# A change to a kernel

A Trainium2 kernel in raw Bass. Each change is traced through the code before it is run; then its result is given, and at the end why.

## The inputs

From the reference program:

~~~python
D_MODEL = 1024
BATCH = 1
SEQ = 512
DEPTH = 2
CHUNK = 64
D_FF = 2816
FFN_RES = 0.5
D_CONV = D_MODEL // 2
CONV_A_WIDTH = 31
N_HEADS_B = 8
HEAD_DIM = 64
D_ATTN = N_HEADS_B * HEAD_DIM
Q_BLOCK = 128
CONV_C_WIDTH = 3
D_SHORT = D_MODEL
N_EVEN = (DEPTH + 1) // 2
N_ODD = DEPTH // 2
D_IN_EVEN = 2 * D_CONV + 3 * D_ATTN + N_HEADS_B
D_IN_ODD = 3 * D_SHORT
EPS = 1e-6
kernel_name = "hybrid_conformer_fox_shortconv_trunk"
_drawn_inputs = setup_inputs
def setup_inputs(seed: int = 0) -> dict:
    key = jax.random.key(seed)
    ks = iter(jax.random.split(key, 32))
    f32 = jnp.float32
    def nrm(shape, fan_in):
        return jax.random.normal(next(ks), shape, f32) * (fan_in ** -0.5)
    def gain(shape):
        return 1.0 + 0.02 * jax.random.normal(next(ks), shape, f32)
    return {
        "x": jax.random.normal(next(ks), (BATCH, SEQ, D_MODEL), f32),
        "ffn1_norm": gain((DEPTH, D_MODEL)),
        "ffn1_w_gate": nrm((DEPTH, D_MODEL, D_FF), D_MODEL),
        "ffn1_w_up": nrm((DEPTH, D_MODEL, D_FF), D_MODEL),
        "ffn1_w_down": nrm((DEPTH, D_FF, D_MODEL), D_FF),
        "mix_norm": gain((DEPTH, D_MODEL)),
        "ffn2_norm": gain((DEPTH, D_MODEL)),
        "ffn2_w_gate": nrm((DEPTH, D_MODEL, D_FF), D_MODEL),
        "ffn2_w_up": nrm((DEPTH, D_MODEL, D_FF), D_MODEL),
        "ffn2_w_down": nrm((DEPTH, D_FF, D_MODEL), D_FF),
        "ev_w_in": nrm((N_EVEN, D_MODEL, D_IN_EVEN), D_MODEL),
        "ev_b_f": jax.random.uniform(next(ks), (N_EVEN, N_HEADS_B), f32, 1.0, 5.0),
        "ev_conv_w": nrm((N_EVEN, CONV_A_WIDTH, D_CONV), CONV_A_WIDTH),
        "ev_conv_b": 0.01 * jax.random.normal(next(ks), (N_EVEN, D_CONV), f32),
        "ev_conv_norm": gain((N_EVEN, D_CONV)),
        "ev_q_norm": gain((N_EVEN, HEAD_DIM)),
        "ev_k_norm": gain((N_EVEN, HEAD_DIM)),
        "ev_w_out": nrm((N_EVEN, D_CONV + D_ATTN, D_MODEL), D_CONV + D_ATTN),
        "od_w_in": nrm((N_ODD, D_MODEL, D_IN_ODD), D_MODEL),
        "od_conv_w": nrm((N_ODD, CONV_C_WIDTH, D_SHORT), CONV_C_WIDTH),
        "od_w_out": nrm((N_ODD, D_SHORT, D_MODEL), D_SHORT),
    }
def setup_inputs(seed=0):
    import zlib
    import numpy as np
    out = dict(_drawn_inputs(seed))
    spreads = {}
    factors = {'ffn1_norm': 3.495,
     'ffn2_norm': 4.824,
     'ev_conv_b': 5.274,
     'ev_conv_norm': 4.657,
     'ev_q_norm': 8.0,
     'ev_k_norm': 8.0}
    for name, (base, spread) in spreads.items():
        noise = np.random.default_rng([zlib.crc32(name.encode()), seed]).standard_normal(out[name].shape)
        drawn = base * np.exp(spread * noise) if base else spread * noise
        out[name] = __import__('jax').numpy.asarray(drawn.astype(out[name].dtype))
    for name, factor in factors.items():
        out[name] = (out[name] * factor).astype(out[name].dtype)
    return out
~~~

## The kernel

This version passes the check below. Parts that the changes do not touch are left out, as marked.

~~~python
import math
from contextlib import ExitStack
import concourse.bass as bass
from concourse import mybir
P = 128
# ... lines 6 to 11 stand in the diff
        self.groups = units // 4
        self.norm = more.get("norm")
        self.next_norm = more.get("next_norm")
        self.gate = more.get("gate")
        self.source = more.get("source")
        self.weights = more.get("weights")
        self.factor = more.get("factor", 1.0)
        self.next = None
def plan(phases):
    unit = pair = gate_act = h = 0
    for n, ph in enumerate(phases):
        ph.unit0, ph.pair0, ph.act0, ph.h0, ph.pair_end = unit, pair, gate_act, h, pair
# ... lines 24 to 28 left out
            if ph.gate == "silu":
                h += ph.units // 2
        if n:
# ... lines 32 to 38 stand in the diff
    FF = t_in["ffn1_w_gate"].shape[2]
    CONV = t_in["ev_conv_w"].shape[2]
    TAPS = t_in["ev_conv_w"].shape[1]
    TAPS_C = t_in["od_conv_w"].shape[1]
    HEADS = t_in["ev_b_f"].shape[1]
    HD = t_in["ev_q_norm"].shape[1]
    ATT = HEADS * HD
    KD, KF, TB = D // P, FF // P, S // P
    CB, AB = CONV // P, ATT // P
    HALF = KF // 2
    QK = 2 * AB
# ... lines 50 to 58 left out
    phases = plan(
# ... lines 60 to 73 left out
    base = -(-nc.sbuf_base // 64) * 64
    end = [base]
    def room(nbytes):
        at = end[0]
        end[0] += -(-nbytes // 32) * 32
        return at
    def at(name, shape, dt, offset):
        return nc.alloc_sbuf_tensor_at(name, shape, dt, offset=offset)
    def own(name, shape, dt=f32):
        return at(name, shape, dt, room(4 * math.prod(shape[1:])))
    ROW = 4 * S
# ... lines 85 to 89 left out
    h_hi, h_lo = at("h_hi", [P, KF, S], f32r, H), at("h_lo", [P, KF, S], f32r, H + KF * ROW)
    raw = own("raw", [P, 4, SLOT])
    w_hi, w_lo = own("w_hi", [P, 2, SLOT], f32r), own("w_lo", [P, 2, SLOT], f32r)
    rstd = own("rstd", [P, S])
    GATE, ACTED, SCALED, HID = room(2 * ROW), room(2 * ROW), room(ROW), room(ROW)
    gate = at("gate", [P, 2, S], f32, GATE)
# ... lines 96 to 107 stand in the diff
    V_CB, V_CN, V_OD = GAINS, GAINS + CB, GAINS + 2 * CB
    V_Q = V_OD + TAPS_C * KD
    NVEC = V_Q + 2
    vec = own("vec", [P, NVEC])
    conv_w = own("conv_w", [P, TAPS * CB])
    qk_gain = own("qk_gain", [P, 2])
# ... lines 114 to 128 left out
    VAT = H + 4 * AB * ROW
    v = at("v", [P, TB, ATT], f32, VAT)
    wf_hi, wf_lo = at("wf_hi", [P, KD, P], f32r, VAT), at("wf_lo", [P, KD, P], f32r, VAT + KD * P * 4)
    CAT = VAT + 2 * TB * ATT * 4
    cat_hi, cat_lo = at("cat_hi", [P, KD, S], f32r, CAT), at("cat_lo", [P, KD, S], f32r, CAT + KD * ROW)
    conv = at("conv", [P, CB, S], f32, CAT)
    qk_raw = at("qk_raw", [P, QK, S], f32, CAT + KD * ROW)
    AIN = CAT + 2 * KD * ROW
    a_in = at("a_in", [P, CB, S], f32, AIN)
# ... lines 138 to 143 left out
    NORM_AT = H + (AB + 2) * ROW
    h_rough = at("h_rough", [2 * HEADS, S], f32, NORM_AT)
    h_mean, h_log = (at(name, [2 * HEADS, S], f32, H + (2 * AB + 2 + n) * ROW)
                      for n, name in enumerate(("h_mean", "h_log")))
    head_rstd = [at(f"head_rstd{n}", [2 * HEADS, S], f32, H + (4 * AB - 2 + n) * ROW)
                 for n in range(2)]
# ... lines 150 to 161 stand in the diff
    pt = [[at(f"pt{par}{c}", [P, HALF_ROWS[c], WIDE], f32, PT[par] + c * TB * WIDE * 4)
           for c in range(2)] for par in range(2)]
    NPR = 8
    PROBS_B = PT[1] + sum(HALF_ROWS) * WIDE * 4
    assert PROBS_B + NPR // 2 * ROW <= XG + 2 * KD * ROW
    probs_a, probs_b = (at(name, [P, NPR // 2, S], f32, off)
                        for name, off in (("probs_a", CAT + KD * ROW), ("probs_b", PROBS_B)))
    y_hi, y_lo = at("y_hi", [P, KD, S], f32r, H), at("y_lo", [P, KD, S], f32r, H + KD * ROW)
    c_in = at("c_in", [P, KD, S], f32, H + 2 * KD * ROW)
    c_out = at("c_out", [P, KD, S], f32, H + 3 * KD * ROW)
    fin = at("fin", [P, 2, S], f32, XG)
    out_rows = at("out_rows", [P, 2, TB, P], f32, XG + 2 * ROW)
    assert end[0] <= nc.sbuf_top, (end[0], nc.sbuf_top)
    DVE_TILES, ACT_TILES = [0, 2], [1, 3]
# ... lines 176 to 188 stand in the diff
    INV_AT, TURN_AT, PT_AT, PV_AT, OUT_AT = 1, 2, 3, 5, 8
    STEPS = TB * (AB - 1) + OUT_AT + 1
    LAST_IN_BANK = 7
# ... lines 192 to 201 left out
    A_SQ, A_SUM = [4, 5, 7, 13], PAIRS
# ... lines 203 to 207 left out
    def raws(ap):
        return ap.bitcast(f32)
    with ExitStack() as ctx:
        bank = [ctx.enter_context(nc.psum_tensor(f"bank{i}", [P, S], f32)) for i in range(BANKS)]
        def sem(name):
            return ctx.enter_context(nc.semaphore(name))
        x_arrived = [sem(f"x_arrived{i}") for i in range(4)]
        first_arrived, first_turned, first_ready = sem("first_arrived"), sem("first_turned"), sem("first_ready")
        tap_made, tap_added = sem("tap_made"), sem("tap_added")
        vec_arrived, conv_arrived, wf_arrived = sem("vec_arrived"), sem("conv_arrived"), sem("wf_arrived")
        w_arrived = [sem(f"w_arrived{i}") for i in range(4)]
        consts_ready, sel_ready, vec_turned, vec_ready = (
            sem("consts_ready"), sem("sel_ready"), sem("vec_turned"), sem("vec_ready"))
        qgain_ready, mask_cleared, identr_ready = (
            sem("qgain_ready"), sem("mask_cleared"), sem("identr_ready"))
        whi_ready, wlo_ready, unit_done = sem("whi_ready"), sem("wlo_ready"), sem("unit_done")
# ... lines 224 to 229 stand in the diff
        gate_scaled, gate_acted, gate_ready, pair_out = (
            sem("gate_scaled"), sem("gate_acted"), sem("gate_ready"), sem("pair_out"))
        hhi_ready, hlo_ready = sem("hhi_ready"), sem("hlo_ready")
# ... lines 233 to 242 left out
        radd_step = sem("radd_step")
        fan_ready, rsel_ready, rsel_step = sem("fan_ready"), sem("rsel_ready"), sem("rsel_step")
# ... lines 245 to 249 left out
        scores_done, max_ready, exp_done = sem("scores_done"), sem("max_ready"), sem("exp_done")
        probs_turned, pt_ready, pv_done = sem("probs_turned"), sem("pt_ready"), sem("pv_done")
        ohi_ready, olo_ready = sem("ohi_ready"), sem("olo_ready")
        conv_done, a_sq, a_added, a_sum = sem("conv_done"), sem("a_sq"), sem("a_added"), sem("a_sum")
# ... lines 254 to 265 left out
        def unit_view(ph, tensor, slot, at_=0):
# ... lines 267 to 273 left out
        def _(sp):
            def load(ph, g, u):
                if isinstance(ph.weights, tuple) and ph.kind == "pair":
                    gw, gc, uw, uc = ph.weights
                    src, c0 = (gw, gc) if u % 2 == 0 else (uw, uc)
                    rows = src.rearrange("(k p) n -> p k n", p=P)
                    src = rows[:, :, bass.ds(c0 + (g * 2 + u // 2) * P, P)]
                elif ph.kind == "resid" and ph.row_tiles == HALF:
                    rows = ph.weights.rearrange("(k p) n -> p k n", p=P)
# ... lines 283 to 290 left out
                else:
                    ww, c0 = ph.weights if isinstance(ph.weights, tuple) else (ph.weights, 0)
# ... lines 293 to 300 left out
            def load_vectors():
# ... lines 302 to 320 left out
                for r in range(0, P, P // 4):
                    sp.dma_start(b_f[r:r + HEADS, :], t_in["ev_b_f"].rearrange("o h -> h o")).then_inc(wf_arrived, 16)
# ... lines 323 to 344 left out
        def _(pool):
            pool.memset(ident[:, :], 0.0).then_inc(consts_ready, 1)
            pool.memset(ones[:, :], 1.0).then_inc(consts_ready, 1)
            pool.memset(sq_sum[:, :], 0.0).then_inc(sq_cleared, 1)
# ... lines 349 to 355 left out
            pool.affine_select(out=ident[:, :], in_=ident[:, :], compare_op=ALU.not_equal, fill=1.0, base=0,
                               pattern=[[-1, P]], channel_multiplier=1).then_inc(consts_ready, 1)
            pool.memset(head_sel[:, :, :], 0.0).then_inc(sel_ready, 1)
            pool.wait_ge(sel_ready, 1)
            for t in range(QK):
                for half in range(2):
# ... lines 362 to 370 stand in the diff
                    pool.wait_ge(ssq_done, norm)
                    pool.memset(sq_sum[:, :], 0.0).then_inc(sq_cleared, 1)
                pool.wait_ge(sq_cleared, norm + 1)
                with pool.Fori(0, KD // 2) as g:
                    for half in range(2):
                        pool.wait_ge(sq_ready, g * 2 + (KD * norm + half + 1))
# ... lines 377 to 382 stand in the diff
                    b, shift = ACT_TILES[m // TAPS], m % TAPS
                    if shift == 0:
                        continue
                    p = m - m // TAPS - 1
# ... lines 387 to 395 stand in the diff
                def one(f, par):
                    src = gate if ph.gate == "none" else acted
                    if ph.gate == "none":
                        pool.wait_ge(gate_scaled, f + (ph.pair0 + 1))
                    else:
                        pool.wait_ge(gate_acted, f + (ph.act0 + 1))
                    if not isinstance(f, int) or ph.pair0 + f > 0:
                        pool.wait_ge(pair_out, f + ph.pair0)
                    pool.tensor_tensor(scaled[:, :], src[:, par, :], rstd[:, :], ALU.mult).then_inc(gate_ready, 1)
                one(0, 0)
                one(1, 1)
                if ph is A_GATE:
                    for f in range(2, n):
                        one(f, f % 2)
                        add_taps(ACT_TAPS_A[2 * f - 4])
                        add_taps(ACT_TAPS_A[2 * f - 3])
                else:
                    with pool.Fori(1, n // 2) as g:
                        for par in range(2):
                            one(g * 2 + par, par)
# ... lines 416 to 421 stand in the diff
                    pool.memset(raws(wf_lo[:, :, :]), 0.0).then_inc(wf_cleared, 1)
                if ph.kind == "pair":
                    gates(ph)
                if ph.kind == "single":
                    with pool.Fori(0, KD) as f:
                        pool.wait_ge(conv3_done, f + 1)
                        tile = c_out[:, bass.ds(f, 1), :]
                        pool.tensor_tensor(tile, tile, rstd[:, :].unsqueeze(1), ALU.mult).then_inc(y_gated, 1)
                if ph is A_GATE:
                    pool.wait_ge(pair_out, ph.pair0 + CB)
# ... lines 432 to 434 left out
                    for n in range(2):
                        for half in range(2):
                            view = head_fan[n][:, half::2, :].rearrange("r j (a c) -> r j a c", a=2)
                            pool.affine_select(out=view, in_=view, compare_op=ALU.not_equal, fill=1.0,
                                               base=-2 * (half * AB + n * AB // 2),
# ... lines 440 to 464 stand in the diff
                            i = 2 * (t - INV_AT) + 1
                            n = (tile_of(i)[1] + 1) * P
                            pool.wait_ge(inv_ready, t - INV_AT + 1)
# ... lines 468 to 480 stand in the diff
                if ph.kind in ("resid", "out") and ph.next_norm is not None:
                    if ph is A_OUT:
# ... lines 483 to 485 left out
        def _(act):
            act.dma_start(first_rows[:, :], t_in["ffn1_norm"].rearrange("l (k p) -> (l k) p", p=P))\
                .then_inc(first_arrived, 16)
            def split_hi(ph, g, u):
                if u >= 4 and isinstance(g, int) and g == ph.groups - 1:
                    ph, g, u = ph.next, 0, u - 4
                    if ph is None:
                        return
                n = ph.row_tiles * P
                i = ph.unit0 + u if not isinstance(g, int) else ph.unit0 + u + 4 * g
                if isinstance(g, int):
                    act.wait_ge(w_arrived[u % 4], 16 * (i // 4 + 1))
                    if ph.kind == "out" and i - ph.unit0 >= 2:
                        act.wait_ge(unit_done, i - 3)
                    elif i >= 2:
                        act.wait_ge(unit_done, i - 1)
                else:
                    act.wait_ge(w_arrived[u % 4], g * 16 + 16 * (i // 4 + 1))
                    act.wait_ge(unit_done, g * 4 + (i - 1))
                c0 = split_place(ph, u)
# ... lines 506 to 511 stand in the diff
                act.activation(xg_hi[:, one, :], x[:, one, :], ACT.Copy, scale=vec[:, bass.ds(j + GAIN_COL[norm], 1)])\
                    .then_inc(xhi_ready, 1)
                act.activation(sq[:, half:half + 1, :], x[:, one, :], ACT.Square).then_inc(sq_ready, 1)
# ... lines 515 to 521 left out
            def head_root(n):
                norm_root(qk_mean, n, h_mean[:, :], h_log[:, :], h_rough[:, :], head_rough)
                act.wait_ge(head_rough, n)
                act.activation(bank[4 + n][0:2 * HEADS, :], h_rough[:, :], ACT.Square).then_inc(qk_root, 1)
            def pair(ph):
                def group(g):
                    first = isinstance(g, int) and g == 0
                    for u in range(4):
                        f, par = g * 2 + u // 2, u // 2
                        if not (first and u in (1, 2)):
                            split_hi(ph, g, u + 2)
                        if first and u == 1:
                            split_hi(ph, g, 4)
                        if ph is A_GATE and first and u == 3:
                            act.wait_ge(wf_arrived, 16 * 5)
                            act.wait_ge(wf_cleared, 2)
# ... lines 538 to 545 stand in the diff
                            if not first:
                                act.wait_ge(gate_ready, f + (ph.pair0 - 1))
                            act.activation(acted[:, par, :], gate[:, par, :], func).then_inc(gate_acted, 1)
                        if ph is A_GATE and not first:
                            conv_taps(ACT_TAPS_A[u])
                        if u % 2 == 1 and ph.gate == "silu":
                            act.wait_ge(pair_out, f + (ph.pair0 + 1))
                            act.activation(h_hi[:, bass.ds(f, 1), :], hid[:, :], ACT.Copy).then_inc(hhi_ready, 1)
# ... lines 554 to 590 left out
            def send(j, par):
# ... lines 592 to 599 left out
                act.activation(out_rows[:, par, :, :], bank[6 + par][:, :].rearrange("p (t c) -> p t c", t=TB),
                               ACT.Copy).then_inc(out_staged, 1)
# ... lines 602 to 605 left out
            def conv_taps(n):
                for m in range(act_taps[0], min(act_taps[0] + n, TAPS * len(ACT_TILES))):
                    b, shift = ACT_TILES[m // TAPS], m % TAPS
                    k = TAPS - 1 - shift
                    wk = conv_w[:, k * CB + b:k * CB + b + 1]
                    if shift == 0:
                        act.wait_ge(pair_out, A_GATE.pair0 + b + 1)
                        act.activation(conv[:, b, :], a_in[:, b, :], ACT.Identity, scale=wk,
# ... lines 614 to 622 stand in the diff
                t = HEAD_ORDER[n]
                dst = q_hi if t < AB else k_hi
# ... lines 625 to 634 stand in the diff
                               scale=vec[:, V_CN + b:V_CN + b + 1]).then_inc(a_acted, 1)
                act.wait_ge(a_acted, b + 1)
                act.activation(cat_hi[:, b, :], a_act[b][:, :], ACT.Copy).then_inc(ahi_ready, 1)
            def attention(ph):
                for t in range(STEPS):
# ... lines 640 to 646 left out
                    if j is not None:
                        act.wait_ge(pv_done, 2 * j + 2)
                        act.activation(cat_hi[:, CB + j, :], bank[6 + j % 2][:, :], ACT.Copy).then_inc(ohi_ready, 1)
                    if 0 <= t - PT_AT < PAIRS:
                        for i in (2 * (t - PT_AT), 2 * (t - PT_AT) + 1):
                            qb, par, chunk = tile_of(i)[1], i % 2, i // 4
# ... lines 653 to 655 left out
                            c0 = qb % 2 * P
                            act.activation(pt[par][chunk % 2][:, 0:qb + 1, c0:c0 + P],
                                           bank[4 + par][:, 0:(qb + 1) * P].rearrange("p (k q) -> p k q", q=P),
                                           ACT.Copy).then_inc(pt_ready, 1)
                    if t < PAIRS:
                        for i in (2 * t, 2 * t + 1):
                            n = (tile_of(i)[1] + 1) * P
                            act.wait_ge(max_ready, i + 1)
                            if i >= NPR:
# ... lines 665 to 685 stand in the diff
            new_x(1, 1, 0)
            with act.Fori(1, KD // 2) as g:
                for half in range(2):
                    new_x(g * 2 + half, half, 0)
            split_hi(phases[0], 0, 1)
            for ph in phases:
# ... lines 692 to 695 left out
                elif ph.kind == "out":
                    merge(ph)
                elif ph.kind == "single":
                    for i in range(ph.units):
                        split_hi(ph, i // 4, i % 4 + 2)
# ... lines 701 to 706 stand in the diff
                    act.activation(qk_gain[:, 1:2], vec[:, V_Q + 1:V_Q + 2], ACT.Copy).then_inc(qgain_ready, 1)
                    for i in range(ph.units):
                        split_hi(ph, i // 4, i % 4 + 2)
                        act.wait_ge(qk_out, i + 1)
                        if i >= 4:
# ... lines 712 to 717 stand in the diff
                            act.activation(lf[3][:, :], lf[2][:, :], ACT.Ln, bias=1.0).then_inc(lf_log, 1)
                        if i == CUM_AT:
                            act.wait_ge(cum_ready, 1)
                            act.wait_ge(gate_ready, A_GATE.pair0 + CB)
                            act.activation(cum_r[:, :], cum[:, :], ACT.Copy).then_inc(cumhi_ready, 1)
# ... lines 723 to 748 left out
        def _(dve):
# ... lines 750 to 761 left out
            def split_lo(ph, g, u):
# ... lines 763 to 768 left out
                c0 = split_place(ph, u)
                dve.tensor_tensor(w_lo[:, u % 2, c0:c0 + n], raw[:, u % 4, 0:n], raws(w_hi[:, u % 2, c0:c0 + n]),
                                  ALU.subtract).then_inc(wlo_ready, 1)
            def xg_low(j, norm):
                dve.wait_ge(xhi_ready, j + (KD * norm + 1))
                one = bass.ds(j, 1)
                dve.scalar_tensor_tensor(xg_lo[:, one, :], x[:, one, :], vec[:, bass.ds(j + GAIN_COL[norm], 1)],
                                         raws(xg_hi[:, one, :]), ALU.mult, ALU.subtract).then_inc(xlo_ready, 1)
# ... lines 777 to 782 left out
            def conv_taps(n, late=False):
                for b, shift in tap_order[taps[0]:taps[0] + n]:
                    k = TAPS - 1 - shift
                    wk = conv_w[:, k * CB + b:k * CB + b + 1]
                    src = a_in[:, b, :] if late else bank[7][:, :]
                    if shift == 0:
                        if b == DVE_TILES[0]:
                            dve.wait_ge(pair_out, A_GATE.pair0 + b + 1)
                        else:
                            dve.wait_ge(conv_done, 1)
                            dve.tensor_copy(bank[7][:, :], a_in[:, b, :]).then_inc(conv_moved, 1)
                            dve.wait_ge(conv_moved, 1)
                        op = dve.tensor_scalar(conv[:, b, :], src, wk, vec[:, V_CB + b:V_CB + b + 1],
                                               ALU.mult, ALU.add)
                    else:
                        dve.wait_ge(step, tap_step[b])
                        op = dve.scalar_tensor_tensor(conv[:, b, shift:S], src[:, 0:S - shift], wk,
                                                      conv[:, b, shift:S], ALU.mult, ALU.add)
                    if k == 0:
                        op.then_inc(conv_done, 1)
                    else:
                        links[0] += 1
                        op.then_inc(step, 1)
                        tap_step[b] = links[0]
                taps[0] += n
            def pair(ph):
                def group(g):
                    first = isinstance(g, int) and g == 0
                    for u in range(4):
                        f, half = g * 2 + u // 2, u // 2
                        if ph is A_GATE and not first and u == 0:
                            dve.wait_ge(wfhi_ready, 1)
                            dve.tensor_tensor(gate_cols(wf_lo),
                                              wf_raw[:, :, :].unsqueeze(2).broadcast_to([P, KD, 4, HEADS]),
                                              raws(gate_cols(wf_hi)), ALU.subtract).then_inc(wflo_ready, 1)
# ... lines 818 to 821 left out
                        if first and u == 3 and ph is phases[0]:
                            dve.wait_ge(vec_turned, 2)
                            dve.tensor_copy(vec[:, FIRST:NVEC], bank[7][:, 0:NVEC - FIRST]).then_inc(vec_ready, 1)
                            dve.tensor_copy(conv_w[:, :], bank[7][:, P:P + TAPS * CB]).then_inc(vec_ready, 1)
# ... lines 826 to 847 left out
                        elif ph.gate == "sigmoid":
                            dst = bank[7][:, :] if f == DVE_TILES[0] else a_in[:, f, :]
# ... lines 850 to 1005 left out
            for j in range(KD + 1):
# ... lines 1007 to 1011 left out
                if j:
# ... lines 1013 to 1015 left out
                    dve.scalar_tensor_tensor(xg_lo[:, j - 1, :], bank[TURN_BANKS[(j - 1) % len(TURN_BANKS)]][:, :],
                                             vec[:, j - 1 + GAIN_COL[0]:j + GAIN_COL[0]], raws(xg_hi[:, j - 1, :]),
                                             ALU.mult, ALU.subtract).then_inc(xlo_ready, 1)
            split_lo(phases[0], 0, 1)
            for ph in phases:
# ... lines 1021 to 1026 left out
                elif ph.kind == "single":
                    for i in range(ph.units):
# ... lines 1029 to 1033 left out
                        dve.tensor_tensor(hid[:, :], bank[i % 4][:, :], c_out[:, i, :], ALU.mult).then_inc(y_out, 1)
# ... lines 1035 to 1037 left out
                elif ph.kind == "qk":
# ... lines 1039 to 1041 left out
                    for i in range(ph.units):
                        dve.wait_ge(unit_done, ph.unit0 + i + 1)
                        dve.tensor_tensor(qk_raw[:, i, :], bank[i % 4][:, :], rstd[:, :], ALU.mult).then_inc(qk_out, 1)
# ... lines 1045 to 1062 left out
                        if i == QK - 1:
                            dve.wait_ge(lorow_step, 3)
                            dve.wait_ge(cumhi_ready, 1)
                            dve.scalar_tensor_tensor(cum_r[:, :], cum[:, :], lo_row[:, 0:1], raws(cum_r[:, :]),
                                                     ALU.mult, ALU.subtract).then_inc(cumlo_ready, 1)
# ... lines 1068 to 1071 left out
        def _(pe):
# ... lines 1073 to 1085 left out
            def projection(ph, g, u, wait_x=False, before=None):
# ... lines 1087 to 1089 left out
                for k in range(KD):
                    if before:
                        before(k)
                    if wait_x:
                        pe.wait_ge(xlo_ready, KD * ph.norm + k + 1)
# ... lines 1095 to 1097 left out
            def pair(ph):
                def group(g):
                    first = isinstance(g, int) and g == 0
                    for u in range(4):
                        if not first:
                            pe.wait_ge((gate_scaled, pair_out)[u % 2], g * 2 + (ph.pair0 + u // 2 - 1))
# ... lines 1104 to 1106 left out
                        projection(ph, g, u, wait_x=first and u == 0, before=hook)
# ... lines 1108 to 1113 left out
                        if first and u == 1 and ph is phases[0]:
                            pe.wait_ge(first_ready, 1)
                            pe.wait_ge(vec_arrived, 16 * 9)
                            pe.transpose(bank[7][:, 0:NVEC - FIRST], vec_rows[:, :],
                                         ident[0:NVEC - FIRST, 0:NVEC - FIRST]).then_inc(vec_turned, 1)
# ... lines 1119 to 1130 stand in the diff
            def turn_x(j):
                n = len(TURN_BANKS)
                if j >= n:
# ... lines 1134 to 1147 left out
            def resid(ph):
# ... lines 1149 to 1151 left out
                def group(g):
                    first = isinstance(g, int) and g == 0
                    for u in range(4):
# ... lines 1155 to 1159 left out
                        for k in range(ph.row_tiles):
                            kk = part * ph.row_tiles + k
                            if first and j == 0:
                                if ph.source == "h":
                                    pe.wait_ge(hlo_ready, phases[phases.index(ph) - 1].h0 + kk + 1)
# ... lines 1165 to 1197 left out
            def merge(ph):
                for g in range(ph.groups):
                    for u in range(4):
                        pe.wait_ge(wlo_ready, 4 * g + ph.unit0 + u + 1)
                        merge_part(ph, g, u, [CB - 1] if g == 0 else list(range(CB)))
            def attention():
# ... lines 1204 to 1211 stand in the diff
                        pe.wait_ge(v_even, t)
                        pe.wait_ge(v_odd, t)
                    else:
# ... lines 1215 to 1217 left out
                    both = [(2 * j + par, slice(par * HD, (par + 1) * HD), bank[score_bank(2 * t + par)]) for par in range(2)]
                    for h, rows, dst in both:
                        pe.matmul(dst[:, 0:n], q_hi[rows, j, qs], k_hi[rows, j, 0:n], start=True, stop=False)
                    for h, rows, dst in both:
                        pe.matmul(dst[:, 0:n], q_hi[rows, j, qs], k_lo[rows, j, 0:n], start=False, stop=False)
# ... lines 1223 to 1236 stand in the diff
                        if i >= 2:
                            pe.wait_ge(pt_ready, i - 1)
                        n = tile_of(i)[1] + 1
# ... lines 1240 to 1258 left out
                for t in range(STEPS):
                    if t < PAIRS:
                        scores(t)
                    if t == A_SUM:
                        pe.wait_ge(exp_done, 2 * t - 2)
                        pe.wait_ge(a_added, CB - 1)
                        pe.matmul(bank[3][:, :], ones[:, :], sq_sum[:, :], start=True, stop=True).then_inc(a_sum, 1)
# ... lines 1266 to 1296 left out
            pe.transpose(bank[7][:, 0:FIRST], first_rows[:, :], ident[0:FIRST, 0:FIRST]).then_inc(first_turned, 1)
            for ph in phases:
# ... lines 1299 to 1304 left out
                elif ph.kind == "single":
                    for i in range(ph.units):
                        if i >= 4:
                            pe.wait_ge(y_out, i - 3)
                        else:
                            pe.wait_ge((gate_scaled, pair_out)[i % 2], ph.pair_end - 1 + i // 2)
                        projection(ph, i // 4, i % 4)
                elif ph.kind == "qk":
                    pe.wait_ge(rstd_ready, 2)
                    for tb in range(TB):
# ... lines 1315 to 1321 stand in the diff
                        else:
                            pe.wait_ge((gate_scaled, pair_out)[i % 2], A_GATE.pair0 + CB - 1 + i // 2)
# ... lines 1324 to 1329 left out
                elif ph.kind == "v":
                    for u in range(ph.units):
                        pe.wait_ge(wlo_ready, ph.unit0 + u + 1)
                        wh, wl = weights(ph, u)
                        for tb in range(TB):
                            if u == 0:
                                pe.wait_ge(qk_out, QK - TB + tb + 1)
# ... lines 1337 to 1350 left out
                    pe.wait_ge(rsel_ready, 2)
# ... lines 1352 to 1355 left out
def kernel(**inputs):
# ... lines 1357 to 1361 left out
    for name in _INS:
        a = np.ascontiguousarray(inputs[name])
        arrays[f"in_{name}"] = a
        t_in[name] = nc.dram_tensor(f"in_{name}", a.shape, mybir.dt.from_np(a.dtype), kind="ExternalInput").ap()
# ... lines 1366 to 1368 left out
~~~

## The check

Each version is built for the chip and then run in the instruction-level simulator with its race detector on. The run must end, and the outputs must be finite and agree with the reference within bounds. A version can fail by a data race, a semaphore race, a deadlock, NaN or inf, wrong values, a read of memory that it has not written, or a refusal by the build. The simulator fills memory that was never written with NaN and refuses most reads of bytes that still belong to an earlier tile.

## Change 1, to the kernel above

~~~diff
--- before.py
+++ after.py
@@ -6,6 +6,7 @@
 BANKS = 8
 EPS = 1e-6
 MASKED = -1.0e30
+LOG_EXP = "natural_log_exp_and_others"
 class Phase:
     def __init__(self, kind, units, row_tiles, **more):
         self.kind, self.units, self.row_tiles = kind, units, row_tiles
@@ -32,7 +33,7 @@
             phases[n - 1].next = ph
     return phases
 def trunk(nc, t_in, out):
-    f32, f32r = mybir.dt.float32, mybir.dt.float32r
+    f32, f32r, bf16 = mybir.dt.float32, mybir.dt.float32r, mybir.dt.bfloat16
     ACT, ALU, AX = mybir.ActivationFunctionType, mybir.AluOpType, mybir.AxisListType
     x_in = t_in["x"]
     _, S, D = x_in.shape
@@ -96,12 +97,14 @@
     acted = at("acted", [P, 2, S], f32, ACTED)
     scaled = at("scaled", [P, S], f32, SCALED)
     hid = at("hid", [P, S], f32, HID)
-    sq = own("sq", [P, 2, S])
+    SQ = room(2 * ROW)
+    sq, sum_hi, sum_lo = at("sq", [P, 2, S], f32, SQ), at("sum_hi", [P, S], f32r, SQ), at("sum_lo", [P, S], f32r, SQ + ROW)
     sq_sum = own("sq_sum", [P, S])
     cum = own("cum", [P, S])
     WIDE = 2 * P
-    ident, ones = own("ident", [P, P]), own("ones", [P, P])
-    ident_r, mask_r = own("ident_r", [P, P], f32r), own("mask_r", [P, P + WIDE], f32r)
+    ident, ones, ones_r = own("ident", [P, P]), own("ones", [P, P]), own("ones_r", [P, P], f32r)
+    mask = own("mask", [P, P])
+    ident_b, mask_b = at("ident_b", [P, P], bf16, room(2 * P)), at("mask_b", [P, P], bf16, room(2 * P))
     GAINS = 6 * KD
     GAIN_COL = [(n % 3 * 2 + n // 3) * KD for n in range(6)]
     FIRST = 2 * KD
@@ -150,12 +153,12 @@
     head_fan = [at(f"head_fan{n}", [2 * HEADS, AB, P], f32, off) for n, off in enumerate((VAT + 2 * KD * P * 4, AIN))]
     qk_nrm = at("qk_nrm", [P, 2, S], f32, ACTED)
     lf = [at(f"lf{i}", [P, S], f32, H + (AB + i) * ROW) for i in range(4)]
-    NPROD = 4
-    tap_prod = at("tap_prod", [P, NPROD, S], f32, CAT + CB * ROW)
+    tap_prod = [at(f"tap_prod{n}", [P, S], f32, off)
+                for n, off in enumerate([CAT + (CB + n) * ROW for n in range(4)] + [GATE, GATE + ROW, HID])]
     qk_sq_at = [sq[:, 0, :], sq[:, 1, :]] + [
         at(f"qk_sq{n}", [P, S], f32, VAT + 2 * KD * P * 4 + (2 + n) * ROW)[:, :] for n in range(2)]
-    row_sel = at("row_sel", [P, HEADS, P], f32r, GATE)
-    row_add = at("row_add", [P, HEADS, P // 2], f32r, HID)
+    SPAN = 16
+    row_sel, row_add = own("row_sel", [P, HEADS, SPAN], f32r), own("row_add", [P, HEADS, SPAN], f32r)
     cum_r = at("cum_r", [P, S], f32r, SCALED)
     HALF_ROWS = [TB, TB // 2]
     PT = [XG + sum(HALF_ROWS) * WIDE * 4 * par for par in range(2)]
@@ -176,13 +179,21 @@
     TAPS_A, TAPS_QK = [0, 4, 3, 4, 4, 4, 4, 4], [2, 2, 3, 2, 4, 1, 4, 1]
     assert sum(TAPS_A) + sum(TAPS_QK[:2]) == TAPS
     TAPS_V, TAPS_T = [2, 2, 2], 1
-    ACT_TAPS_A, ACT_TAPS_QK, ACT_TAPS_V = [3, 3, 4, 3], [0, 4, 4, 4, 4, 4, 5, 5], [2, 3, 2, 3, 3, 2]
+    ACT_TAPS_A, ACT_TAPS_QK, ACT_TAPS_V = [3, 3, 4, 3], [0, 4, 4, 4, 4, 4, 5, 5], [2, 3, 3, 3, 4, 4]
     ACT_TAPS_T = {t: 1 for t in range(1, 5)}
-    assert sum(ACT_TAPS_A + ACT_TAPS_QK + ACT_TAPS_V) + sum(ACT_TAPS_T.values()) == TAPS * len(ACT_TILES)
+    assert sum(ACT_TAPS_A + ACT_TAPS_QK + ACT_TAPS_V) == TAPS * len(ACT_TILES)
+    EARLY = sum(ACT_TAPS_A) - sum(ACT_TAPS_A) // TAPS - 1
+    PROD_HOME, PROD_PAST = [], []
+    for n in range(len(ACT_TILES) * (TAPS - 1)):
+        homes = range(4 if n < EARLY else len(tap_prod))
+        past = {h: max([m for m in range(n) if PROD_HOME[m] == h], default=-1) for h in homes}
+        PROD_HOME.append(min(homes, key=lambda h: past[h]))
+        PROD_PAST.append(past[PROD_HOME[n]])
     HEAD_ORDER = [half * AB + j for j in range(AB) for half in range(2)]
     CUM_AT = 6
     V_FANS = [(0, 2), (1, 0), (2, 0), (2, 2), (3, 0), (3, 1)]
     Q_ORDER = [TB - 1, TB - 2, 1, 0]
+    SPLIT_NORM = 2
     TILES = HEADS * TB
     PAIRS = TILES // 2
     CHUNKS = PAIRS // 2
@@ -224,6 +235,7 @@
         x_turned = sem("x_turned")
         x_new, xhi_ready, xlo_ready = sem("x_new"), sem("xhi_ready"), sem("xlo_ready")
         sq_ready, sq_added, sq_cleared = sem("sq_ready"), sem("sq_added"), sem("sq_cleared")
+        sumhi_ready, sumlo_ready, onesr_ready = sem("sumhi_ready"), sem("sumlo_ready"), sem("onesr_ready")
         log_ready = sem("log_ready")
         ssq_done, mean_ready, root_ready, rstd_ready = (
             sem("ssq_done"), sem("mean_ready"), sem("root_ready"), sem("rstd_ready"))
@@ -362,9 +374,9 @@
                     pool.memset(head_sel[half * HD:(half + 1) * HD, t, 2 * t + half:2 * t + half + 1], 1.0)\
                         .then_inc(sel_ready, 1)
             pool.wait_ge(sel_ready, 1 + 2 * QK)
-            pool.memset(raws(mask_r[:, :]), 0.0).then_inc(mask_cleared, 1)
+            pool.memset(mask[:, :], 0.0).then_inc(mask_cleared, 1)
             pool.wait_ge(mask_cleared, 1)
-            pool.affine_select(out=mask_r[:, P:2 * P], in_=raws(mask_r[:, P:2 * P]), compare_op=ALU.is_ge,
+            pool.affine_select(out=mask[:, :], in_=mask[:, :], compare_op=ALU.is_ge,
                                fill=MASKED, base=0, pattern=[[-1, P]], channel_multiplier=1).then_inc(sel_ready, 1)
             def add_squares(norm):
                 if norm:
@@ -377,6 +389,11 @@
                         pool.tensor_tensor(sq_sum[:, :], sq_sum[:, :], sq[:, half, :], ALU.add)\
                             .then_inc(sq_added, 1)
                         pool.wait_ge(sq_added, g * 2 + (KD * norm + half + 1))
+                if norm < SPLIT_NORM:
+                    return
+                pool.tensor_copy(sum_hi[:, :], sq_sum[:, :]).then_inc(sumhi_ready, 1)
+                pool.wait_ge(sumhi_ready, norm - SPLIT_NORM + 1)
+                pool.tensor_tensor(sum_lo[:, :], sq_sum[:, :], raws(sum_hi[:, :]), ALU.subtract).then_inc(sumlo_ready, 1)
             pool_taps = [0]
             def add_taps(n):
                 for m in range(pool_taps[0], min(pool_taps[0] + n, TAPS * len(ACT_TILES))):
@@ -387,9 +404,22 @@
                     pool.wait_ge(tap_made, m + 1)
                     if p:
                         pool.wait_ge(tap_added, p)
-                    pool.tensor_tensor(conv[:, b, shift:S], conv[:, b, shift:S], tap_prod[:, p % NPROD, 0:S - shift],
+                    pool.tensor_tensor(conv[:, b, shift:S], conv[:, b, shift:S], tap_prod[PROD_HOME[p]][:, 0:S - shift],
                                        ALU.add).then_inc(tap_added, 1)
                 pool_taps[0] += n
+            def norm_squares(n):
+                b = (0, 1, 3, 2)[n]
+                if b in DVE_TILES:
+                    pool.wait_ge(conv_done, DVE_TILES.index(b) + 1)
+                else:
+                    pool.wait_ge(tap_added, (TAPS - 1) * (ACT_TILES.index(b) + 1))
+                if n >= 2:
+                    pool.wait_ge(a_added, n - 1)
+                pool.tensor_tensor(sq[:, n % 2, :], conv[:, b, :], conv[:, b, :], ALU.mult).then_inc(a_sq, 1)
+                if n:
+                    pool.wait_ge(a_sq, n + 1)
+                    first = sq[:, 0, :] if n == 1 else sq_sum[:, :]
+                    pool.tensor_tensor(sq_sum[:, :], first, sq[:, n % 2, :], ALU.add).then_inc(a_added, 1)
             def gates(ph):
                 pool.wait_ge(rstd_ready, ph.norm + 1)
                 n = ph.units // 2
@@ -416,6 +446,18 @@
             for ph in phases:
                 if ph.norm == 0 and ph.kind == "pair":
                     add_squares(0)
+                    pool.memset(raws(row_sel[:, :, :]), 0.0).then_inc(rsel_step, 1)
+                    pool.memset(raws(row_add[:, :, :]), 0.0).then_inc(radd_step, 1)
+                    for n, off in enumerate(range(0, P, 32)):
+                        sign = 1.0 if n % 2 == 0 else -1.0
+                        pool.wait_ge(rsel_step, n + 1)
+                        pool.affine_select(out=row_sel[:, :, :], in_=raws(row_sel[:, :, :]), compare_op=ALU.not_equal,
+                                           fill=sign, base=-off, pattern=[[-1, HEADS], [0, SPAN]],
+                                           channel_multiplier=1).then_inc(rsel_ready if n == 3 else rsel_step, 1)
+                        pool.wait_ge(radd_step, n + 1)
+                        pool.affine_select(out=row_add[:, :, :], in_=raws(row_add[:, :, :]), compare_op=ALU.not_equal,
+                                           fill=-sign, base=-off, pattern=[[-1, HEADS], [0, SPAN]],
+                                           channel_multiplier=1).then_inc(rsel_ready if n == 3 else radd_step, 1)
                 if ph is A_GATE:
                     pool.wait_ge(unit_done, ph.unit0)
                     pool.memset(raws(wf_hi[:, :, :]), 0.0).then_inc(wf_cleared, 1)
@@ -440,25 +482,10 @@
                                                pattern=[[-2, AB // 2], [-1, 2], [0, HD]], channel_multiplier=1)\
                                 .then_inc(fan_ready, 1)
                     pool.wait_ge(fan_ready, 6)
-                    pool.wait_ge(rstd_ready, 2)
-                    pool.wait_ge(gate_acted, ph.act0 + CB)
-                    pool.wait_ge(pair_out, ph.pair0 + CB)
-                    pool.memset(raws(row_sel[:, :, :]), 0.0).then_inc(rsel_step, 1)
-                    pool.memset(raws(row_add[:, :, :]), 0.0).then_inc(radd_step, 1)
-                    for n, off in enumerate(range(0, P, 32)):
-                        sign = 1.0 if n % 2 == 0 else -1.0
-                        pool.wait_ge(rsel_step, n + 1)
-                        pool.affine_select(out=row_sel[:, :, :], in_=raws(row_sel[:, :, :]), compare_op=ALU.not_equal,
-                                           fill=sign, base=-off, pattern=[[-1, HEADS], [0, P]],
-                                           channel_multiplier=1).then_inc(rsel_ready if n == 3 else rsel_step, 1)
-                        pool.wait_ge(radd_step, n + 1)
-                        pool.affine_select(out=row_add[:, :, :], in_=raws(row_add[:, :, :]), compare_op=ALU.not_equal,
-                                           fill=-sign, base=-off, pattern=[[-1, HEADS], [0, P // 2]],
-                                           channel_multiplier=1).then_inc(rsel_ready if n == 3 else radd_step, 1)
                     for n in range(QK):
                         add_taps(ACT_TAPS_QK[n])
                 if ph is VP:
-                    add_taps(sum(ACT_TAPS_V))
+                    add_taps(sum(ACT_TAPS_V) - sum(ACT_TAPS_T.values()))
                     pool.wait_ge(ssq_done, 2)
                     for t in range(STEPS):
                         if 0 <= t - INV_AT < PAIRS:
@@ -468,13 +495,8 @@
                             pool.tensor_scalar(probs(i, n), probs(i, n), row_inv[:, i:i + 1], None, ALU.mult)\
                                 .then_inc(probs_odd, 1)
                         add_taps(ACT_TAPS_T.get(t, 0))
-                        if t in A_SQ[1:]:
-                            b = A_SQ.index(t)
-                            pool.wait_ge(a_sq, b + 1)
-                            if b > 1:
-                                pool.wait_ge(a_added, b - 1)
-                            first = sq[:, 0, :] if b == 1 else sq_sum[:, :]
-                            pool.tensor_tensor(sq_sum[:, :], first, sq[:, b % 2, :], ALU.add).then_inc(a_added, 1)
+                        if t in A_SQ:
+                            norm_squares(A_SQ.index(t))
                     pool.wait_ge(a_rstd, 1)
                     for b in range(CB):
                         pool.tensor_tensor(conv[:, b, :], conv[:, b, :], rstd[:, :], ALU.mult).then_inc(a_scaled, 1)
@@ -506,6 +528,8 @@
                 act.activation(w_hi[:, u % 2, c0:c0 + n], raw[:, u % 4, 0:n], ACT.Copy).then_inc(whi_ready, 1)
             def new_x(j, half, norm):
                 act.wait_ge(x_new, j + (KD * norm + 1))
+                if norm > SPLIT_NORM and isinstance(j, int) and j == 0:
+                    act.wait_ge(ssq_done, norm)
                 if not isinstance(j, int) or KD * norm + j >= 2:
                     act.wait_ge(sq_added, j + (KD * norm - 1))
                 one = bass.ds(j, 1)
@@ -538,8 +562,12 @@
                             act.activation(gate_cols(wf_hi), wf_raw[:, :, :].unsqueeze(2).broadcast_to([P, KD, 4, HEADS]),
                                            ACT.Copy).then_inc(wfhi_ready, 1)
                         if first and u == 0:
+                            if ph.norm >= SPLIT_NORM:
+                                split_hi(ph, g, 3)
+                            act.preload_act_table_set(LOG_EXP)
                             norm_root(mean_ready, ph.norm + 1, mean_sq[:, :], log_mean[:, :], rough[:, :], root_ready)
-                            split_hi(ph, g, 3)
+                            if ph.norm < SPLIT_NORM:
+                                split_hi(ph, g, 3)
                         if u % 2 == 0 and ph.gate != "none":
                             func = ACT.Silu if ph.gate == "silu" else ACT.Sigmoid
                             act.wait_ge(gate_scaled, f + (ph.pair0 + 1))
@@ -614,9 +642,9 @@
                                        bias=vec[:, V_CB + b:V_CB + b + 1]).then_inc(tap_made, 1)
                         continue
                     p = m - m // TAPS - 1
-                    if p >= NPROD:
-                        act.wait_ge(tap_added, p - NPROD + 1)
-                    act.activation(tap_prod[:, p % NPROD, 0:S - shift], a_in[:, b, 0:S - shift], ACT.Copy,
+                    if PROD_PAST[p] >= 0:
+                        act.wait_ge(tap_added, PROD_PAST[p] + 1)
+                    act.activation(tap_prod[PROD_HOME[p]][:, 0:S - shift], a_in[:, b, 0:S - shift], ACT.Copy,
                                    scale=wk).then_inc(tap_made, 1)
                 act_taps[0] += n
             def qk_high(n):
@@ -625,10 +653,6 @@
                 act.wait_ge(qk_scaled, n + 1)
                 act.activation(dst[:, t % AB, :], qk_nrm[:, n % 2, :], ACT.Copy,
                                scale=qk_gain[:, t // AB:t // AB + 1]).then_inc(qkhi_ready, 1)
-            def norm_squares(b, n):
-                if n >= 2:
-                    act.wait_ge(a_added, n - 1)
-                act.activation(sq[:, n % 2, :], conv[:, b, :], ACT.Square).then_inc(a_sq, 1)
             def conv_silu(b):
                 act.wait_ge(a_scaled, b + 1)
                 act.activation(a_act[b][:, :], conv[:, b, :], ACT.Silu,
@@ -665,21 +689,10 @@
                                 act.wait_ge(probs_turned, i - NPR + 1)
                             act.activation(probs(i, n), bank[score_bank(i)][:, 0:n], ACT.Exp, bias=neg_max[:, i:i + 1],
                                            accum_out=row_sum[:, i:i + 1]).then_inc(exp_done, 1)
-                    conv_taps(ACT_TAPS_T.get(t, 0))
-                    if t in A_SQ:
-                        n = A_SQ.index(t)
-                        if n < 2:
-                            act.wait_ge(conv_done, 1)
-                            act.wait_ge(tap_added, (TAPS - 1) * n)
-                        elif n == 2:
-                            act.wait_ge(tap_added, (TAPS - 1) * 2)
-                        else:
-                            act.wait_ge(conv_done, 2)
-                        norm_squares((0, 1, 3, 2)[n], n)
                     if t == A_ROOT:
                         norm_root(am_ready, 1, a_mean[:, :], a_log[:, :], a_rough[:, :], ar_ready)
             act.wait_ge(consts_ready, 3)
-            act.activation(ident_r[:, :], ident[:, :], ACT.Copy).then_inc(identr_ready, 1)
+            act.activation(ident_b[:, :], ident[:, :], ACT.Copy).then_inc(identr_ready, 1)
             act.wait_ge(first_ready, 1)
             new_x(0, 0, 0)
             split_hi(phases[0], 0, 0)
@@ -701,6 +714,8 @@
                         act.wait_ge(y_out, i + 1)
                         act.activation(y_hi[:, i, :], hid[:, :], ACT.Copy).then_inc(yhi_ready, 1)
                 elif ph.kind == "qk":
+                    act.wait_ge(sel_ready, 2 + 2 * QK)
+                    act.activation(mask_b[:, :], mask[:, :], ACT.Copy).then_inc(identr_ready, 1)
                     act.wait_ge(vec_ready, 2)
                     act.activation(qk_gain[:, 0:1], vec[:, V_Q:V_Q + 1], ACT.Copy, scale=1.0 / math.sqrt(HD))\
                         .then_inc(qgain_ready, 1)
@@ -712,6 +727,7 @@
                             act.wait_ge(qk_sum, i - 3)
                         act.activation(qk_sq_at[i % 4], qk_raw[:, i, :], ACT.Square).then_inc(qk_sq, 1)
                         if i == 1:
+                            act.preload_act_table_set(LOG_EXP)
                             act.wait_ge(lf_abs, 1)
                             act.activation(lf[2][:, :], lf[1][:, :], ACT.Exp, scale=-1.0).then_inc(lf_exp, 1)
                             act.wait_ge(lf_exp, 1)
@@ -1119,12 +1135,18 @@
                             pe.wait_ge(conv_arrived, 16)
                             pe.transpose(bank[7][:, P:P + TAPS * CB], conv_rows[:, :],
                                          ident[0:TAPS * CB, 0:TAPS * CB]).then_inc(vec_turned, 1)
-                        if first and u == 0 and ph is not phases[0]:
+                        if first and u == (1 if ph.norm >= SPLIT_NORM else 0) and ph is not phases[0]:
                             sum_squares(ph)
                 run_groups(ph, group)
             def sum_squares(ph):
-                pe.wait_ge(sq_added, KD * (ph.norm + 1))
-                pe.matmul(bank[6][:, :], ones[:, :], sq_sum[:, :], start=True, stop=True).then_inc(ssq_done, 1)
+                if ph.norm < SPLIT_NORM:
+                    pe.wait_ge(sq_added, KD * (ph.norm + 1))
+                    pe.matmul(bank[6][:, :], ones[:, :], sq_sum[:, :], start=True, stop=True).then_inc(ssq_done, 1)
+                    return
+                pe.wait_ge(onesr_ready, 1)
+                pe.wait_ge(sumlo_ready, ph.norm - SPLIT_NORM + 1)
+                pe.matmul(bank[6][:, :], ones_r[:, :], sum_hi[:, :], start=True, stop=False)
+                pe.matmul(bank[6][:, :], ones_r[:, :], sum_lo[:, :], start=False, stop=True).then_inc(ssq_done, 1)
             def late_squares(k):
                 if k == 2:
                     sum_squares(phases[0])
@@ -1204,8 +1226,7 @@
                 def scores(t):
                     qb = Q_ORDER[t % TB]
                     n, j = max((qb + 1) * P, WIDE), t // TB
-                    qs, c0 = slice(qb * P, (qb + 1) * P), max(qb - 1, 0) * P
-                    m0 = (qb - c0 // P) * P
+                    qs = slice(qb * P, (qb + 1) * P)
                     if t == 0:
                         pe.wait_ge(qk_scaled, QK)
                     elif t <= 2:
@@ -1223,14 +1244,15 @@
                     for h, rows, dst in both:
                         pe.matmul(dst[:, 0:n], q_lo[rows, j, qs], k_hi[rows, j, 0:n], start=False, stop=False)
                     for h, rows, dst in both:
-                        pe.matmul(dst[:, 0:n], row_sel[rows, h, :], cum_r[rows, 0:n], start=False, stop=False)
+                        pe.matmul(dst[:, 0:n], row_sel[rows, h, 0:1].broadcast_to([HD, P]),
+                                  cum_r[rows, 0:n], start=False, stop=False)
                     for h, rows, dst in both:
-                        pe.matmul(dst[:, 0:n].rearrange("p (k c) -> p k c", c=P // 2), cum_r[rows, qs],
-                                  row_add[rows, h:h + 1, :].broadcast_to([HD, 2 * n // P, P // 2]),
+                        pe.matmul(dst[:, 0:n].rearrange("p (k c) -> p k c", c=SPAN), cum_r[rows, qs],
+                                  row_add[rows, h:h + 1, :].broadcast_to([HD, n // SPAN, SPAN]),
                                   start=False, stop=False)
                     for h, rows, dst in both:
-                        pe.matmul(dst[:, c0:c0 + WIDE], ident_r[:, :], mask_r[:, P - m0:P - m0 + WIDE],
-                                  start=False, stop=True).then_inc(scores_done, 1)
+                        pe.matmul(dst[:, qs], ident_b[:, :], mask_b[:, :], start=False, stop=True)\
+                            .then_inc(scores_done, 1)
                 def turn(t):
                     for i in (2 * t, 2 * t + 1):
                         pe.wait_ge(probs_odd if i % 2 else probs_even, t + 1)
@@ -1315,7 +1337,7 @@
                         last = pe.transpose(bank[4][:, tb * P:(tb + 1) * P], rstd[:, tb * P:(tb + 1) * P], ident[:, :])
                     last.then_inc(col_done, 1)
                     pe.wait_ge(sel_ready, 2 + 2 * QK)
-                    pe.wait_ge(identr_ready, 1)
+                    pe.wait_ge(identr_ready, 2)
                     for i in range(ph.units):
                         if i >= 4:
                             pe.wait_ge(qk_out, i - 3)
~~~

### Trace

1. Hunks in order.
 - `LOG_EXP` constant; the `bf16` name.
 - SBUF: `sq` becomes a view at `SQ`, with `sum_hi`, `sum_lo` over its halves; `ones_r`, `mask`, `ident_b`, `mask_b` are new; `ident_r`, `mask_r` go.
 - `tap_prod` becomes seven separate homes, three in GATE, GATE+ROW, HID; `row_sel`, `row_add` get own memory with `SPAN` 16.
 - Tap schedule, `PROD_HOME`, `PROD_PAST`, `SPLIT_NORM`.
 - Semaphores `sumhi_ready`, `sumlo_ready`, `onesr_ready`.
 - Pool: mask on `mask`; the sum split in `add_squares`; `norm_squares` moved from ACT; selector building moved earlier.
 - ACT: `ssq_done` wait in `new_x`, table preloads, order of `split_hi(ph, g, 3)`, tap homes, `ident_b`, `mask_b`.
 - PE: `sum_squares` in two f32r matmuls for norm 2 and up; broadcast selector operands; bf16 mask matmul; `identr_ready` 2.

2. Space. In bytes per partition: `ones_r` +512, `mask` +512, `ident_r` -512, `mask_r` -1536, `ident_b` and `mask_b` +512, the selectors 2 × 8·16·4 = +1024. The net is +512 bytes. The limit cannot be formed from the printed lines; the growth is small.

3. Tap counts. `ACT_TAPS_A` sums to 13, `ACT_TAPS_QK` to 30, `ACT_TAPS_V` to 19: 62 = 31·2, so the assert holds. Pool adds 13 in A_GATE, 30 in QK, 19 - 4 = 15 in V, then one at each of t = 1..4, also 62. ACT now makes all products before attention. Could it stall on a home that Pool frees only later? `EARLY` = 13 - 0 - 1 = 12, so from p = 12 seven homes are open. The last product, p = 59, waits for the add of about p = 52; Pool has finished p = 55 before its step loop, and that loop needs attention only from `t = INV_AT`. The last four products sit in distinct homes of seven, so nothing waits on the loop. This closes.

4. Are GATE and HID free at p = 12? A_GATE's 13 taps are m = 0..12, so p = 12 is m = 13, first made in QK. There ACT has passed `act.wait_ge(qk_out, i + 1)`, and `qk_out` follows PE's projections, which wait for `gate_scaled` and `pair_out` of the gate pairs; ACT's own reads of `gate` end in `gate_acted`, which Pool and `pair_out` follow. HID is not written by a sigmoid pair in the printed lines, which go to `bank[7]` or `a_in`. Reuse is guarded by `act.wait_ge(tap_added, PROD_PAST[p] + 1)`. No fault here.

5. Pool's `norm_squares`, at t = 4, 5, 7, 13. n = 0: `conv_done` 1, writes `sq[:, 0]`. n = 1: `tap_added` 30, writes `sq[:, 1]`, waits `a_sq` 2, sums into `sq_sum`, giving `a_added` 1. n = 2 (b = 3): `tap_added` 60 — 62 less two first taps is exactly 60, and Pool has issued them all by t = 4; it waits `a_added` 1 before overwriting `sq[:, 0]`. n = 3 (b = 2): `conv_done` 2 and `a_added` 2. PE waits for `a_added` CB - 1 = 3. Old readers of `sq` in QK precede the scores, which Pool has followed through `inv_ready`; `sq_sum`'s old reader is covered by `pool.wait_ge(ssq_done, 2)`. Ordered.

6. Selectors. `rsel_step` gets 1 from the memset and 3 from n = 0..2; the waits reach 4. `radd_step` likewise, and `rsel_ready` ends at 2, which PE waits for. The removed waits guarded GATE and HID, which the selectors no longer use. `row_sel[rows, h, 0:1].broadcast_to([HD, P])` is a step-0 stationary of 64 × 128; `row_add` fills n // 16 spans of 16, so n = 256 gives 16 × 16 and n = 512 gives 32 × 16, both matching the output. Partitions stay in dim 0.

7. Mask. For qb = 0, n = 256, but only columns 0:128 are used by exp (`(tile_of(i)[1] + 1) * P`), so masking only `qs` suffices. For qb = 3 the diagonal block 384:512 gets the triangle. -1e30 is representable in bf16's range. `ident_b` and `mask_b` are written by ACT, giving `identr_ready` 2, the value that PE waits for. The old block wrote `mask_r` columns outside the triangle as zeros, so the result is the same.

8. `sum_hi` and `sum_lo` overlay `sq`. Pool has summed both halves (the loop waits on `sq_added`) before the copy; then `sumhi_ready` orders the subtraction. The next overwrite is `new_x` for norm 3, j = 0, which waits `ssq_done` 3, posted by the second matmul of norm 2. Ordered. `sumlo_ready` is norm - 1 increments by norm, and PE waits for norm - 2 + 1. Consistent.

9. The remaining operand of the new matmuls is `ones_r`. Who writes it? Its occurrences in the diff are the allocation `own("ones_r", [P, P], f32r)` and the two `pe.matmul(bank[6][:, :], ones_r[:, :], ...)`. No added `activation`, `tensor_copy` or `memset` has it as output: the ACT hunk at `consts_ready` writes only `ident_b`, and the Pool hunks write `mask`, the sums, `conv`, the selectors and squares. There is no DVE hunk.

10. And `onesr_ready`? It is created by `sem("onesr_ready")` and waited for by `pe.wait_ge(onesr_ready, 1)`. No added line carries `.then_inc(onesr_ready, 1)`. Could an omitted line do so? The name is added by this diff, and the omitted lines are untouched by it, so they stood in the earlier passing version, where neither name existed. No increment exists.

11. When is the wait met? `sum_squares` returns early for norm 0 and 1. For the first pair phase with norm 2, at u = 1 of the first group, PE reaches `pe.wait_ge(onesr_ready, 1)` with the semaphore at 0. PE's stream stops, so `ssq_done` never reaches 3. DVE stops for `ssq_done` 3, the norm's root on ACT then waits for a mean that cannot come, and Pool (`rstd_ready`, norm + 1 = 3) stops behind them. This happens on every schedule. The read of unwritten `ones_r` stands behind that wait and is never executed.

12. Remaining places. The new order of `split_hi(ph, g, 3)` asks `unit_done` for unit 1 of the phase, which PE finishes its projection for before `sum_squares` at u = 1; that would be fine. `preload_act_table_set` is a builder call whose conduct the printed lines do not show; the set named is one that holds both exp and ln by the Trainium skill's page on ScalarE activation LUTs.

13. Weighing. The races looked for in attention and in the shared buffers closed. One fault is certain: a wait on a semaphore that nothing increments, met by PE in the second feed-forward of the first layer. The forecast is a hang, found at build or at run.

Verdict before the run: it deadlocks (chance of passing: 3 in 100).

### Result

The version deadlocked.

~~~text
DeadlockException: Deadlock detected!
simulate(): machine quiescent with 14 timeline(s) still parked — deadlock:
  The program has branches, so an instruction said to be still to come may never run.
  Core 0: PE is stuck at I-6749 (EventSemaphore, just before kernel.py:1148): onesr_ready (Sem135) is 0 and must be >= 1. Nothing found on this core adds to it.
  Core 0: ACT is stuck at I-2252 (Activation, kernel.py:543): mean_ready (Sem138) is 2 and must be >= 3. DVE I-3862 (TensorScalarPtr, kernel.py:844) would add 1, but DVE is stuck a
~~~

## Trying a fix

Steps 9 to 11 found this: `onesr_ready` (Sem135) stays 0 at PE's I-6749, so `mean_ready` stays 2 of 3 at ACT's I-2252; the message is cut at DVE's I-3862. The repair must supply both a rounded `ones_r` and its increment. ACT's `consts_ready` wait already covers `ones`.

~~~diff
--- before.py
+++ after.py
@@ -694,4 +694,5 @@
             act.wait_ge(consts_ready, 3)
             act.activation(ident_b[:, :], ident[:, :], ACT.Copy).then_inc(identr_ready, 1)
+            act.activation(ones_r[:, :], ones[:, :], ACT.Copy).then_inc(onesr_ready, 1)
             act.wait_ge(first_ready, 1)
             new_x(0, 0, 0)
~~~

The copy fills all of `ones_r` in its own memory, and its completion raises `onesr_ready` to the 1 that PE asks for, so the data and the wait are both supplied. The value 1.0 is exact in the rounded type. The patch adds no space and changes no other count. The remaining risk is a fault in the later split sums or in the second layer, which the deadlock kept from running; a pass is likely. Chance of passing: 84 in 100.

The patched version passed the check.

The pass confirms that the added copy supplies both the data and the count, and that nothing behind the wait fails the check; the patched version was not run on a chip. It cures the fault and gives up no part of the change.

## Why change 1 failed

The rule is that a wait for a count needs increments that can reach it; it comes from the code and the message. Before the change `sum_squares` multiplied `ones` by `sq_sum` for every norm, with no `onesr_ready` to wait for, so these lines could not park there.

A chip would hang too: the Trainium skill's page on debugging hangs names an unsatisfiable set of semaphore waits as a usual cause.

The trace in hindsight. Steps 9 to 11 decided it.

Step 5's `inv_ready` ordering of the old `sq` readers, step 4's HID claim and step 12's preload rested partly on left-out lines; the patched version's pass settles those for the simulator's check. That version leaves the lines examined in steps 3 to 8 untouched.

To carry over. For each wait that a change adds, find the increments that can reach its count without standing behind that wait, in every branch and phase that reaches it. For each buffer that a change adds, find the line that writes it before it is read.
